# A change to a kernel

A Trainium2 kernel in raw Bass. Each change is traced through the code before it is run; then its result is given, and at the end why.

## The inputs

From the reference program:

~~~python
D_MODEL = 1024
BATCH = 1
SEQ = 512
DEPTH = 2
GRID_W = 64
CTX_LEN = 256
HEAD_DIM = 64
D_MIX = D_MODEL
W_SC = D_MIX // 4
W_CF = D_MIX // 4
W_GA = D_MIX // 4
W_WA = D_MIX - W_SC - W_CF - W_GA
N_HEADS_GA = W_GA // HEAD_DIM
N_KV_GA = N_HEADS_GA // 2
N_HEADS_WA = W_WA // HEAD_DIM
N_KV_WA = N_HEADS_WA // 2
SC_WIDTH = 3
CF_WIDTH = 31
WINDOW = 128
BLOCK = 128
ROPE_THETA = 10000.0
N_GROUPS = 4
N_PER_GROUP = 8
N_EXPERTS = N_GROUPS * N_PER_GROUP
TOP_K = 2
D_EXPERT = D_MODEL // 2
MOE_BLOCK = 128
NORM_EPS = 1e-6
NEG = -1e30
PROJ_SIZES = (W_SC, W_SC, W_SC, 2 * W_CF,
              W_GA, N_KV_GA * HEAD_DIM, N_KV_GA * HEAD_DIM,
              W_WA, N_KV_WA * HEAD_DIM, N_KV_WA * HEAD_DIM)
D_IN = sum(PROJ_SIZES)
kernel_name = 'hybrid_head_group_flow_block'
_drawn_inputs = setup_inputs
def setup_inputs(seed: int = 0) -> dict:
    key = jax.random.key(seed)
    ks = iter(jax.random.split(key, 27))
    L, D = DEPTH, D_MODEL
    def nrm(shape, scale):
        return jax.random.normal(next(ks), shape, jnp.float32) * scale
    def gain(shape):
        return 1.0 + nrm(shape, 0.05)
    return {
        'x': nrm((BATCH, SEQ, D), 1.0),
        'c': nrm((BATCH, D), 1.0),
        'ctx': nrm((BATCH, CTX_LEN, D), 1.0),
        'c_ctx': nrm((D,), 1.0),
        'mod_w': nrm((L, D, 6 * D), 0.5 * D ** -0.5),
        'mod_b': nrm((L, 6 * D), 0.02),
        'norm1_g': gain((L, D)),
        'norm2_g': gain((L, D)),
        'w_in': nrm((L, D, D_IN), D ** -0.5),
        'conv_a_w': nrm((L, SC_WIDTH, W_SC), SC_WIDTH ** -0.5),
        'conv_b_w': nrm((L, CF_WIDTH, W_CF), CF_WIDTH ** -0.5),
        'conv_b_b': nrm((L, W_CF), 0.02),
        'ln_b_g': gain((L, W_CF)),
        'ln_b_b': nrm((L, W_CF), 0.02),
        'qn_c_g': gain((L, HEAD_DIM)),
        'kn_c_g': gain((L, HEAD_DIM)),
        'qn_d_g': gain((L, HEAD_DIM)),
        'kn_d_g': gain((L, HEAD_DIM)),
        'sink_d': nrm((L, N_HEADS_WA), 0.5),
        'w_out': nrm((L, D_MIX, D), D_MIX ** -0.5),
        'rg_w': nrm((L, D, N_GROUPS), D ** -0.5),
        'rg_b': nrm((L, N_GROUPS), 0.01),
        're_w': nrm((L, D, N_EXPERTS), D ** -0.5),
        're_b': nrm((L, N_EXPERTS), 0.01),
        'e_gate': nrm((L, N_EXPERTS, D, D_EXPERT), D ** -0.5),
        'e_up': nrm((L, N_EXPERTS, D, D_EXPERT), D ** -0.5),
        'e_down': nrm((L, N_EXPERTS, D_EXPERT, D), D_EXPERT ** -0.5),
    }
def setup_inputs(seed=0):
    import zlib
    import numpy as np
    out = dict(_drawn_inputs(seed))
    spreads = {}
    factors = {'ctx': 2.824,
     'conv_b_b': 7.803,
     'ln_b_g': 5.269,
     'ln_b_b': 8.0,
     'qn_c_g': 8.0,
     'kn_c_g': 8.0,
     'qn_d_g': 8.0,
     'kn_d_g': 8.0,
     'sink_d': 8.0,
     'rg_b': 52.759,
     're_b': 6.211}
    for name, (base, spread) in spreads.items():
        noise = np.random.default_rng([zlib.crc32(name.encode()), seed]).standard_normal(out[name].shape)
        drawn = base * np.exp(spread * noise) if base else spread * noise
        out[name] = __import__('jax').numpy.asarray(drawn.astype(out[name].dtype))
    for name, factor in factors.items():
        out[name] = (out[name] * factor).astype(out[name].dtype)
    return out
~~~

## The kernel

This version passes the check below. Parts that the changes do not touch are left out, as marked.

~~~python
from contextlib import ExitStack
import concourse.bass as bass
from concourse import mybir
F32 = mybir.dt.float32
I32 = mybir.dt.int32
U32 = mybir.dt.uint32
ACT = mybir.ActivationFunctionType
ALU = mybir.AluOpType
AX = mybir.AxisListType
P = 128
D = 1024
KD = D // P
S = 512
C = 256
DEPTH = 2
XT, CT = S // P, C // P
NT = XT + CT
TOK = S + C
HD = 64
# ... lines 20 to 22 left out
NE = NG * NPG
DE = 512
B = 64
# ... lines 26 to 31 left out
CONST = {}
# ... lines 33 to 36 left out
    CONST[_name] = (_at, _width)
    _at += _width
N_CONST = _at
# ... lines 40 to 47 left out
SLOTS = 6
SLOT = 4096
QKV_UNITS = 2 * NT
# ... lines 51 to 69 left out
def chunk_of(layer, step):
# ... lines 71 to 73 left out
    if kind == "conv":
        first = 768 if n >= 6 else 512 if n >= 4 else 0
# ... lines 76 to 80 left out
        if chunk_of(layer, step) not in chunks:
# ... lines 82 to 85 left out
HELD = 3
PIECES = [(kind, third) for third in range(HELD) for kind in KINDS]
# ... lines 88 to 100 left out
    before = sum(chunks_in(m, slot) + pieces_in(m, slot) for m in range(layer))
# ... lines 102 to 105 left out
def hybrid_flow_block(nc, x, ctx_tokens, conditions, consts, smalls, rows, w_mod, w_in, w_out, w_router,
                      e_gate, e_up, e_down, out):
    stack = ExitStack()
    with stack:
        def sb(name, shape, dt=F32):
            return stack.enter_context(nc.sbuf_tensor(name, shape, dt))
        def sem(name):
            return stack.enter_context(nc.semaphore(name))
        def sems(name):
            return [sem(f"{name}{layer}") for layer in range(DEPTH)]
# ... lines 116 to 118 left out
        mod_vec = [nc.dram_tensor(f"mod_vec{l}", (2, 4 * D), F32, kind="Internal").ap() for l in range(DEPTH)]
        ring = sb("ring", [P, SLOTS, SLOT])
        xres = sb("xres", [P, NT, D])
        r1 = sb("r1", [P, 6144])
        r2 = sb("r2", [P, 6144])
        r3 = sb("r3", [P, 6144])
        const = sb("const", [P, N_CONST])
        small = sb("small", [P, DEPTH, N_SMALL])
        row = sb("row", [P, DEPTH, N_ROW])
        cond = sb("cond", [P, KD, 32])
        mod_row = sb("mod_row", [P, 512])
        mod = sb("mod", [P, DEPTH, 2 * KD, 2])
        mod_in = sb("mod_in", [P, 256])
        amp = sb("amp", [P, 2, KD])
# ... lines 133 to 138 left out
        inverse = mod_row[:, 0:2 * P].rearrange("p (b n) -> p b n", b=2)
        inv_rows = mod_row[:, 2 * P:3 * P]
        stat = sb("stat", [P, 4, 4])
        nsink = sb("nsink", [P, DEPTH, 4])
        router_w = sb("router_w", [P, KD, NG + NE])
        h1T = r1[:, :].rearrange("p (i k t) -> p i k t", i=NT, k=KD)
        kT_pad = r1[:, 0:3072].rearrange("p (g kv t) -> p g kv t", g=2, kv=2)
        prob = r1[:, 3072:4608].rearrange("p (b n) -> p b n", b=2)
        probT = r1[:, 4608:6144].rearrange("p (b n) -> p b n", b=2)
        h2T = r1[:, 0:2048].rearrange("p (b k t) -> p b k t", b=2, k=KD)
        h2_tok = r1[:, 2048:4096].rearrange("p (b n) -> p b n", b=2)
        scratch = r1[:, 4096:5120].rearrange("p (b n) -> p b n", b=2)
        catT = r2[:, :].rearrange("p (k t) -> p k t", k=8)
        glu_w = 15 + S + 15 + C + 15
        glu = r2[:, 3072:3072 + 2 * glu_w].rearrange("p (i t) -> p i t", i=2)
# ... lines 154 to 160 stand in the diff
        hid = r2[:, 5376:5632]
        hidT = r2[:, 5632:5888].rearrange("p (j h t) -> p j h t", j=2, h=2)
        y_rows = r3[:, 4608:5120]
        xn = r3[:, :].rearrange("p (i n) -> p i n", i=NT)
        v_tok = r3[:, 0:1536].rearrange("p (i n) -> p i n", i=NT)
        qT = r3[:, 1536:4608].rearrange("p (i t) -> p i t", i=4)
        kT = r3[:, 4608:6144].rearrange("p (i t) -> p i t", i=2)
        cx_w = 1 + S + 1 + C + 1
        cx = r3[:, 1536:1536 + 2 * cx_w].rearrange("p (i t) -> p i t", i=2)
        conv_a = r3[:, 4608:6144].rearrange("p (i t) -> p i t", i=2)
        g1_b = r3[:, 0:2048].rearrange("p (j n) -> p j n", j=2)
        amp2_b = r3[:, 2048:4096].rearrange("p (j n) -> p j n", j=2)
        sh2_b = r3[:, 4096:6144].rearrange("p (j n) -> p j n", j=2)
        g2_rows = r1[:, 4096:5120].rearrange("p (j n) -> p j n", j=2)
        g2_block = r1[:, 5120:5632]
        y_pair = [v.rearrange("p (c n) -> p c n", c=2) for v in (
            r1[:, 0:2048], r1[:, 2048:4096], r2[:, 0:2048], r2[:, 2048:4096], r2[:, 4096:6144], r3[:, 4096:6144])]
        def part(first, *dims):
# ... lines 179 to 190 stand in the diff
        def sml(layer, name):
# ... lines 192 to 197 stand in the diff
        list_context = sb("list_context", [P, MAXB + 1])
        idx_gather = sb("idx_gather", [P, 1], U32)
        idx_scatter = sb("idx_scatter", [P, 1], U32)
        gates = sb("gates", [P, 2, NT])
        ps = stack.enter_context(nc.psum_tensor("ps", [P, 8, 512], F32))
        ps_flat = ps[:, :, :].rearrange("p b n -> p (b n)")
        consts_in = sem("consts_in")
        rows_in = sem("rows_in")
        slot_in = [sem(f"slot_in{s}_") for s in range(HELD * len(KINDS))]
        vec = sem("vector_step")
        act_step = sem("scalar_step")
        cond_ready = sem("cond_ready")
        mod_psum = sems("mod_psum")
        mod_rows, mod_turned, mod_ready = sem("mod_rows"), sem("mod_turned"), sem("mod_ready")
        xn_ready = sem("xn_ready")
        rms_std = sems("rms_std")
        h1_psum, h1_act, h1_vec = sem("h1_psum"), sem("h1_act"), sem("h1_vec")
        conv_psum, conv_act, conv_mul = sems("conv_psum"), sem("conv_act"), sem("conv_mul")
        pads_ready = sem("pads_ready")
        qkv_psum, qk_square, qk_sums, qk_stds = sem("qkv_psum"), sem("qk_square"), sem("qk_sums"), sem("qk_stds")
        qk_scaled, qk_ready, qkT_psum, qkT_ready = sem("qk_scaled"), sem("qk_ready"), sem("qkT_psum"), sem("qkT_ready")
        conv_done, ln_psum, ln_centred, ln_sq = sems("conv_done"), sem("ln_psum"), sem("ln_centred"), sem("ln_sq")
        ln_stds, ln_rstds, ln_done = sems("ln_stds"), sems("ln_rstds"), sems("ln_done")
        s_psum, neg_max, exp_done, sink_exp = sems("s_psum"), sems("neg_max"), sems("exp_done"), sems("sink_exp")
        pT_psum, pT_ready, o_psum, o_ready = sems("pT_psum"), sems("pT_ready"), sems("o_psum"), sems("o_ready")
# ... lines 223 to 226 left out
        mod_stored, mod_loaded, mod_summed, mod_vec_ready = (sem("mod_stored"), sem("mod_loaded"), sem("mod_summed"),
                                                             sem("mod_vec_ready"))
        out_psum, out_read, x_mid = sems("out_psum"), sems("out_read"), sems("x_mid")
        h2_ready, h2_stored = sems("h2_ready"), sems("h2_stored")
        h2T_psum, h2T_ready, logit_psum = sems("h2T_psum"), sems("h2T_ready"), sems("logit_psum")
        router_in = sem("router_in")
        route_exp = sems("route_exp")
        chosen, rank_psum, onehots, list_psum, route_done = (sems("chosen"), sems("rank_psum"), sems("onehots"),
                                                             sems("list_psum"), sems("route_done"))
        idx_copied, gathered, scattered = sems("idx_copied"), sems("gathered"), sems("scattered")
        gate_psum, up_psum, silu_ready, hid_ready = sems("gate_psum"), sems("up_psum"), sems("silu_ready"), sems("hid_ready")
        xgT_psum, xgT_ready, hidT_psum, hidT_ready = sems("xgT_psum"), sems("xgT_ready"), sems("hidT_psum"), sems("hidT_ready")
        hidT_second = sems("hidT_second")
        y_psum, y_ready = sems("y_psum"), sems("y_ready")
        tile_in = [sem(f"tile_in{i}_") for i in range(NT)]
# ... lines 242 to 247 stand in the diff
            return NT if layer == 0 else XT
        def streams_of(layer):
            return [(0, 0, S), (1, S, C)][:2 if layer == 0 else 1]
        def key_tiles(layer, group, i):
            if i >= XT:
                return 0, 0
            return (0, XT) if group == 0 else (max(i - 1, 0), min(i + 2, XT))
        def score_bank(u):
            return 2 - u % 2 * 2
        def early_tiles(layer):
            return tiles_of(layer) - 2
        def units_of(layer):
            return [(i, g, kv, r) for i in range(tiles_of(layer)) for g in range(2) for kv in range(2) for r in range(2)]
        def is_full(layer, i):
            return layer == 0 or i < XT
# ... lines 263 to 269 left out
        def bc_list(layer):
            return [(n, dst, j) for n, (_, dst) in enumerate(VECTORS) for j, _, _ in streams_of(layer)]
# ... lines 272 to 287 left out
        def slot_ap(slot):
            return ring[:, slot, :] if slot < SLOTS else late_slots[slot - SLOTS]
        def piece_ap(layer, kind, third):
            return slot_ap(piece_slot(layer, kind, third)).rearrange("p (k n) -> p k n", k=4 if kind == "down" else 8)
        @block.sync
        def _(sp):
            sp.dma_start(const[:, :], consts).then_inc(consts_in, 16)
            sp.dma_start(small[:, :, :], smalls.rearrange("l p n -> p l n")).then_inc(consts_in, 16)
            sp.dma_start(cond[:, :, :], conditions).then_inc(consts_in, 16)
            for i in range(NT):
                src = x[0, i * P:(i + 1) * P, :] if i < XT else ctx_tokens[0, (i - XT) * P:(i - XT + 1) * P, :]
                sp.dma_start(xres[:, i, :], src).then_inc(tile_in[i], 16)
            matrices = {"mod": w_mod, "w_in": w_in, "w_out": w_out}
            def used(layer, j):
# ... lines 302 to 304 left out
                if kind == "w_in":
                    return {768: (conv_psum[m], 4), 0: (conv_psum[m], 8), 512: (conv_psum[m], 10),
                            1280: (qkv_psum, QKV_UNITS * m + NT), 1792: (qkv_psum, QKV_UNITS * m + 2 * NT)}[a]
                return out_psum[m], tiles_of(m) * (a // 512 + 1)
            def load_chunk(layer, j):
                kind, m, a, width = CHUNKS[layer][j]
                src = matrices[kind][m][D * a:D * (a + width)].rearrange("(p n) -> p n", p=P)
                slot = chunk_slot(layer, j)
                sp.dma_start(ring[:, slot, 0:KD * width], src).then_inc(slot_in[slot], 16)
            experts_of = {"gate": e_gate, "up": e_up, "down": e_down}
            def load_piece(layer, kind, third, e):
# ... lines 316 to 325 stand in the diff
                load_piece(layer, "down", third, e)
            def broadcasts(layer, first, end, signal):
                done = bc_ready[signal][layer]
                for b in range(first, end):
                    n, dst, j = bc_list(layer)[b]
                    src = mod_vec[layer][j:j + 1, n * D:(n + 1) * D]
                    if dst is g2_rows:
                        sp.dma_start(dst[0:HD, j, :], src[:, 0:512].partition_broadcast(HD)).then_inc(done, 16)
                        sp.dma_start(dst[HD:P, j, :], src[:, 512:D].partition_broadcast(HD)).then_inc(done, 16)
                    else:
                        sp.dma_start(dst[:, j, :], src.partition_broadcast(P)).then_inc(done, 16)
            def blocks_up_to(e):
                return sp.value_load(blk_table[0:1, bass.ds(e + 1, 1)], min_val=1, max_val=MAXB)
            for layer in range(DEPTH):
                n_chunks = len(CHUNKS[layer])
                for j in range(n_chunks):
                    if j >= SLOTS:
                        sp.wait_ge(*used(layer, j - SLOTS))
                    elif layer:
                        kind, third = PIECES[j]
                        if kind == "gate":
                            end = blocks_up_to(NE // HELD * HELD + third)
                        sp.wait_ge({"gate": gate_psum, "up": up_psum, "down": y_psum}[kind][layer - 1], end)
                        if j == 1:
                            for i in range(tiles_of(layer - 1)):
                                sp.wait_ge(tile_in[i], 16 * (layer + 1))
                    load_chunk(layer, j)
                    if layer == 0 and j == MOD_FIRST:
                        for m in range(DEPTH):
                            sp.dma_start(row[:, m, :], rows[m].partition_broadcast(P)).then_inc(rows_in, 16)
                tiles = tiles_of(layer)
                for n, (kind, third) in enumerate(PIECES):
                    if n < SLOTS:
                        sp.wait_ge(*used(layer, n_chunks + n - SLOTS))
# ... lines 360 to 384 stand in the diff
                pe.wait_ge(slot_in[chunk_slot(layer, j)], 16 * chunk_turn(layer, j))
            def mod_sums(n):
                wait_chunk(0, chunk_index(0, ("mod", n)))
                if n >= 2:
                    pe.wait_ge(mod_rows, n - 1 if n <= MOD_CONV else n)
                w = chunk_ap(0, chunk_index(0, ("mod", n)))
                for k in range(2):
                    for g in range(4):
                        mm = pe.matmul(ps[32 * g:32 * g + 32, mod_bank(n), :], cond[:, 2 * g + k, :], w[:, 2 * g + k, :],
                                       start=(k == 0), stop=(k == 1), tile_position=(0, 32 * g))
                mm.then_inc(mod_psum[n // 12], 1)
            def mod_turn(n):
                pe.wait_ge(mod_rows, n + 1)
                for t in range(4):
                    at = 8 * turned_before(n) + 2 * t
                    mm = pe.matmul(ps[:, turned_bank(n), at:at + 2], mod_row[:, t * P:(t + 1) * P], cst("select"),
                                   start=True, stop=True)
                mm.then_inc(mod_turned, 1)
            def h1_transposes(layer, first, end):
                for i in range(first, end):
                    pe.wait_ge(xn_ready, NT * layer + i + 1)
# ... lines 406 to 408 left out
                    for k in range(KD):
                        at = i % 2 * 1024 + k * P
                        mm = pe.transpose(ps_flat[:, at:at + P], xn[:, i, k * P:(k + 1) * P], ident)
                    mm.then_inc(h1_psum, 1)
# ... lines 413 to 417 left out
            def conv_projection(layer, ct):
                _, _, first, _ = chunk_of(layer, ("conv", ct))
# ... lines 420 to 430 left out
                for j, t0, tn in streams_of(layer):
                    for k in range(KD):
                        if layer == 0 and at == 0 and j == 0:
                            h1_slice_ready(k)
                        mm = pe.matmul(ps[:, (ct % 2) * 2 + j, 0:tn], w[:, k, col:col + P],
                                       h1T[:, t0 // P:(t0 + tn) // P, k, :], start=(k == 0), stop=(k == KD - 1))
                mm.then_inc(conv_psum[layer], 1)
            def qk_transposes(layer, u):
                i = u % NT
                pe.wait_ge(qk_ready, QKV_UNITS * layer + u + 1)
                if u >= 2:
                    pe.wait_ge(qkT_ready, QKV_UNITS * layer + u - 1)
# ... lines 443 to 448 left out
            def qkv_projection(layer, u):
# ... lines 450 to 456 left out
                if u >= 2:
                    pe.wait_ge(qk_scaled, QKV_UNITS * layer + u - 1)
# ... lines 459 to 461 left out
                for k in range(KD):
                    mm = pe.matmul(ps[:, 4 + u % 2, c0:512], h1T[:, i, k, :], chunk_ap(layer, n)[:, k, c0:512],
                                   start=(k == 0), stop=(k == KD - 1))
                mm.then_inc(qkv_psum, 1)
                if u >= (1 + QKV_AHEAD if layer else 1):
                    qk_transposes(layer, u - 1)
            def ln_sums(layer, which):
                if which == 0:
                    pe.wait_ge(conv_done[layer], 2 * len(streams_of(layer)))
                else:
                    pe.wait_ge(ln_sq, 2 * layer + 2)
                    for t in range(tiles_of(layer)):
                        for i in range(2):
                            mm = pe.matmul(ps[:, 2, t:t + 1], square[:, i, t * P:(t + 1) * P], ones[:, 0:1],
                                           start=(i == 0), stop=(i == 1))
                    mm.then_inc(ln_psum, 1)
                    return
                for j, t0, tn in streams_of(layer):
                    for i in range(2):
                        mm = pe.matmul(ps[:, 2 + j, 0:tn], ones, catT[:, 2 + i, t0:t0 + tn], start=(i == 0), stop=(i == 1))
                mm.then_inc(ln_psum, 1)
            def ln_spread(layer):
                pe.wait_ge(ln_rstds[layer], 1)
                for t in range(tiles_of(layer)):
                    mm = pe.transpose(ps_flat[:, 1024 + t * P:1024 + (t + 1) * P],
                                      ln_rstd[:, t:t + 1].to_broadcast([P, P]), ident)
                mm.then_inc(ln_psum, 1)
# ... lines 489 to 508 left out
            def attend(layer, u, unit, last_pT):
                i, group, kv, r = unit
                a, b = key_tiles(layer, group, i)
                tiles = list(range(a, b)) + list(range(XT, NT))
# ... lines 513 to 516 left out
                for n in range(len(tiles)):
                    at = 512 - w + n * P
                    mm = pe.transpose(ps_flat[:, 2048 + at:2048 + at + P], prob[:, u % 2, at:at + P], ident)
                mm.then_inc(pT_psum[layer], 1)
            def weigh(layer, pair, unit):
                i, group, kv, _ = unit
                a, b = key_tiles(layer, group, i)
                tiles = list(range(a, b)) + list(range(XT, NT))
                w = (b - a) * P
                pe.wait_ge(pT_ready[layer], 2 * pair + 2)
                if pair >= 2:
                    pe.wait_ge(o_ready[layer], pair - 1)
                for n, t in enumerate(tiles):
                    at = 512 - w + n * P
                    for r in range(2):
                        mm = pe.matmul(ps[r * HD:(r + 1) * HD, 6 + pair % 2, 0:P],
# ... lines 533 to 537 left out
            def attention(layer):
                units = units_of(layer)
                pe.wait_ge(qkT_ready, QKV_UNITS * layer + NT)
                pe.wait_ge(ln_centred, 3 * layer + 3)
                scores(layer, 0, units[0])
                if layer == 0:
                    pe.wait_ge(mod_ready, 3)
                    pe.wait_ge(mod_rows, 12 * DEPTH)
                scores(layer, 1, units[1])
                pe.wait_ge(qk_scaled, QKV_UNITS * layer + QKV_UNITS)
# ... lines 548 to 557 left out
                pe.wait_ge(o_ready[layer], len(units) // 2)
                return last_pT
            def h2_transposes(layer, i):
                pe.wait_ge(h2_ready[layer], i + 1)
                if i >= 1:
                    pe.wait_ge(h2T_ready[layer], i)
                for k in range(KD):
                    mm = pe.transpose(ps_flat[:, 2048 + k * P:2048 + (k + 1) * P], h2_tok[:, i % 2, k * P:(k + 1) * P], ident)
                mm.then_inc(h2T_psum[layer], 1)
            def logits(layer, i):
# ... lines 568 to 570 left out
                for k in range(KD):
                    mm = pe.matmul(ps[:, 6 if i < early_tiles(layer) else 7, i * 36:(i + 1) * 36], h2T[:, i % 2, k, :], router_w[:, k, :],
                                   start=(k == 0), stop=(k == KD - 1))
                mm.then_inc(logit_psum[layer], 1)
            def out_projection(layer):
                tiles = tiles_of(layer)
                n0 = [c[0] for c in CHUNKS[layer]].index("w_out")
                for u in range(2 * tiles):
# ... lines 579 to 586 left out
                    for k in range(8):
                        mm = pe.matmul(ps[:, u % 2, :], catT[:, k, i * P:(i + 1) * P], w[:, k, :],
                                       start=(k == 0), stop=(k == 7))
                    mm.then_inc(out_psum[layer], 1)
# ... lines 591 to 594 left out
                logits(layer, tiles - 2)
                h2_transposes(layer, tiles - 1)
                logits(layer, tiles - 1)
            def ranks(layer):
                tiles = tiles_of(layer)
                picked = part(0, NT, NE)
                earlier = part(1354, NT, NE)
                total = part(1546, NE)
                early = early_tiles(layer)
                for n, (a, b) in enumerate(((0, early), (early, tiles))):
                    pe.wait_ge(chosen[layer], n + 1)
                    pe.matmul(ps[:, 0, a * NE:b * NE], cst("before"), picked[:, a:b, :], start=True, stop=False)
                    pe.matmul(ps[:, 0, a * NE:b * NE], ones, earlier[:, a:b, :], start=False, stop=True)
                pe.matmul(ps[:, 1, 0:NE], ones, total, start=True, stop=True).then_inc(rank_psum[layer], 1)
            def lists(layer):
# ... lines 610 to 616 stand in the diff
                def in_transpose(j):
                    return pe.transpose(ps[:, 4, j * P:(j + 1) * P], xg[:, j * P:(j + 1) * P], ident)
                def in_transposes():
                    for j in range(3):
                        in_transpose(j)
                    in_transpose(3).then_inc(xgT_psum[layer], 1)
                def side_by_side(bank, width, x, w, k, first, last):
                    for g in range(2):
                        mm = pe.matmul(ps[g * B:(g + 1) * B, bank, 0:width], x, w[:, k, g * width:(g + 1) * width],
                                       start=(k == first), stop=(k == last), tile_position=(0, g * B))
                    return mm
# ... lines 628 to 643 stand in the diff
                            mm = side_by_side(1, DE // 2, xgT[:, k % 4, k // 4, :], up, k, 0, KD - 1)
                        mm.then_inc(up_psum[layer], 1)
                        pe.wait_ge(gathered[layer], 16 * q + 32)
                        for j in range(3):
                            in_transpose(j)
                        for j in range(2):
                            pe.wait_ge(hid_ready[layer], 2 * q + j + 1)
                            pe.transpose(ps[:, 2 + 3 * j, 0:P], hid[:, j * P:(j + 1) * P], ident).then_inc(hidT_psum[layer], 1)
                            if j == 0:
                                in_transpose(3).then_inc(xgT_psum[layer], 1)
                        pe.wait_ge(y_ready[layer], q + 1)
                        weights_in("down", third, turn)
                        pe.wait_ge(hidT_ready[layer], q + 1)
                        for k in (0, 2):
                            side_by_side(3, D // 2, hidT[:, 0, k // 2, :], down, k, 0, 3)
                        pe.wait_ge(hidT_second[layer], q + 1)
                        for k in (1, 3):
                            mm = side_by_side(3, D // 2, hidT[:, 1, k // 2, :], down, k, 0, 3)
                        mm.then_inc(y_psum[layer], 1)
                pe.wait_ge(gathered[layer], 16)
                in_transposes()
                with pe.Fori(0, NE // HELD) as turn:
# ... lines 666 to 672 stand in the diff
                turned = None
                started = False
                for kind, n in steps_before_attention(layer):
                    if kind != "mod" and not started:
                        if turned is not None:
# ... lines 678 to 710 left out
                pe.wait_ge(route_done[layer], 1)
                experts(layer)
        @block.vector
        def _(ve):
# ... lines 715 to 745 left out
            def scale_tokens(layer, i):
# ... lines 747 to 749 left out
                nc.vector.tensor_scalar(xn[:, i, :], xres[:, i, :], rstd[:, i:i + 1], None,
                                        ALU.mult).then_inc(xn_ready, 1)
# ... lines 752 to 800 left out
            def conv_a_group(layer):
# ... lines 802 to 810 left out
                for i in range(2):
                    ve.wait_ge(conv_mul, 2 * layer + i + 1)
                    for tap in range(TAPS_A):
                        for j, t0, tn in streams_of(layer):
                            src = cx[:, i, t0 + j + tap:t0 + j + tap + tn]
                            dst = conv_a[:, i, t0:t0 + tn]
# ... lines 817 to 834 left out
            def conv_b_tap(layer, tap):
                w = sml(layer, "conv_b")
                ns = len(streams_of(layer))
                for i in range(2):
                    if tap:
                        settle(0 if tap == TAPS_B - 1 else ns)
                    for j, t0, tn in streams_of(layer):
                        src = glu[:, i, t0 + 15 * j + tap:t0 + 15 * j + tap + tn]
                        dst = catT[:, 2 + i, t0:t0 + tn]
# ... lines 844 to 854 left out
            def square_sums(layer, u):
                c0, h0 = (0, 0) if is_full(layer, u % NT) else (256, 4)
                ve.wait_ge(qk_square, QKV_UNITS * layer + u + 1)
                nc.vector.tensor_reduce(qk_sum[:, h0:6], qk_tmp[:, c0:384].rearrange("p (h d) -> p h d", d=HD),
                                        AX.X, ALU.add).then_inc(qk_sums, 1)
            def rotate(layer, u):
# ... lines 861 to 866 left out
                ve.wait_ge(qk_stds, QKV_UNITS * layer + u + 1)
                own(nc.vector.reciprocal(qk_rstd[:, h0:6], qk_std[:, h0:6]))
                settle()
                if u >= 1:
                    ve.wait_ge(qkT_psum, QKV_UNITS * layer + u)
# ... lines 872 to 882 left out
                ve.wait_ge(qk_scaled, QKV_UNITS * layer + u + 1)
# ... lines 884 to 888 left out
                if i >= XT:
                    ins.then_inc(qk_ready, 1)
# ... lines 891 to 893 left out
                cos = cst("cos")[:, i * HD:(i + 1) * HD]
# ... lines 895 to 904 left out
                nc.vector.tensor_tensor(qk[:, :], qk[:, :], qk_tmp[:, :], ALU.add).then_inc(qk_ready, 1)
            def store_qk(layer, u):
                group, i = divmod(u, NT)
                ve.wait_ge(qkT_psum, QKV_UNITS * layer + u + 1)
# ... lines 909 to 956 left out
            def pair_out(layer, pair, unit):
# ... lines 958 to 961 left out
                nc.vector.tensor_tensor(catT[:, 4 + 2 * group + kv, i * P:(i + 1) * P], ps[:, 6 + pair % 2, 0:P],
                                        inv_rows[:, :], ALU.mult).then_inc(o_ready[layer], 1)
# ... lines 964 to 978 left out
            def residual(layer, u):
                tiles = tiles_of(layer)
# ... lines 981 to 986 left out
                if u >= 2:
                    ve.wait_ge(x_mid[layer], u - 1)
                nc.vector.tensor_tensor(scratch[:, u % 2, :], ps[:, u % 2, :], g1_b[:, j, cols], ALU.mult).then_inc(out_read[layer], 1)
                ve.wait_ge(out_read[layer], u + 1)
                nc.vector.tensor_tensor(xres[:, i, cols], xres[:, i, cols], scratch[:, u % 2, :], ALU.add).then_inc(x_mid[layer], 1)
            def norm2(layer, i):
# ... lines 993 to 1004 left out
                nc.vector.tensor_tensor(h2_tok[:, i % 2, :], h2_tok[:, i % 2, :], sh2_b[:, j, :],
                                        ALU.add).then_inc(h2_ready[layer], 1)
            def route_parts(layer):
                t = tiles_of(layer)
                return {"logit": part(192, NT, NG + NE), "tmp": part(408, NT, NE), "one": (part(600, NT, NE), part(792, NT, NE)),
                        "g_one": part(984, NT, NG), "g_tmp": part(1008, NT, NG), "best": part(1032, NT),
                        "index": part(1038, NT), "top": (part(1044, NT), part(1050, NT)), "ask": part(1062, NT, NG + 1),
                        "picked": part(0, NT, NE), "earlier": part(1354, NT, NE), "total": part(1546, NE)}
            def choose(layer, a, b):
# ... lines 1014 to 1023 left out
                def wide(v, n):
                    return v.unsqueeze(2).to_broadcast([P, t, n])
                def over_tiles(v, n):
                    return v.unsqueeze(1).to_broadcast([P, t, n])
                def first_best(values, names, n, best_, hot, work):
# ... lines 1029 to 1031 left out
                    settle()
                    own(nc.vector.tensor_scalar(work, work, -1000.0, 1000.0, ALU.mult, ALU.add))
                    settle()
                    own(nc.vector.tensor_tensor(work, work, over_tiles(names, n), ALU.add))
                    settle()
                    own(nc.vector.tensor_reduce(index, work, AX.X, ALU.min))
# ... lines 1038 to 1043 stand in the diff
                settle()
                first_best(glog, cst("slot")[:, 0:NG], NG, best, g_one, g_tmp)
                own(nc.vector.tensor_tensor(ask[:, :, 0:NG], glog, wide(best, NG), ALU.subtract))
                own(nc.vector.tensor_scalar(g_one, g_one, -1.0, -NEG, ALU.add, ALU.mult))
                settle()
                for i in range(t):
                    own(nc.vector.tensor_tensor(elog[:, i, :].rearrange("p (g e) -> p g e", g=NG),
                                                elog[:, i, :].rearrange("p (g e) -> p g e", g=NG),
                                                g_one[:, i, :].unsqueeze(2).to_broadcast([P, NG, NPG]), ALU.add))
# ... lines 1053 to 1069 left out
                nc.vector.tensor_tensor(ask[:, :, NG:NG + 1], top[1].unsqueeze(2), top[0].unsqueeze(2),
                                        ALU.subtract).then_inc(chosen[layer], 1)
            def route(layer):
                t = tiles_of(layer)
                parts = route_parts(layer)
                best = part(1032, NT)[:, 0:t]
                p_grp = part(1056, NT)[:, 0:t]
                answer = part(1092, NT, NG + 1)[:, 0:t, :]
                rank = part(1130, NT, NE)[:, 0:t, :]
                sizes = part(1322, NE).bitcast(I32)
                blocks = part(1738, NE)
                ends = part(1770, NE)
                starts = part(1802, NE)
                zeros = part(1834, NE)
                dest = part(1870, 2, NT)[:, :, 0:t]
                dest_q = part(1882, 2, NT)[:, :, 0:t]
                dest_r = part(1894, 2, NT)[:, :, 0:t]
# ... lines 1087 to 1097 stand in the diff
                    own(nc.vector.tensor_scalar(value[:, c, :], cst("token")[:, 0:t], float(c * t * P), None, ALU.add))
                ve.wait_ge(rank_psum[layer], 1)
                own(nc.vector.tensor_scalar(sizes, ps[:, 1, 0:NE], 1.0, float(B - 1), ALU.max, ALU.add))
                settle()
                own(nc.vector.tensor_scalar(sizes, sizes, 6, None, ALU.arith_shift_right))
                settle()
# ... lines 1104 to 1109 left out
                own(nc.vector.scalar_tensor_tensor(out=rank, in0=starts.unsqueeze(1).to_broadcast([P, t, NE]), scalar=float(B),
# ... lines 1111 to 1113 left out
                own(nc.vector.tensor_tensor(spread, both, rank.unsqueeze(1).to_broadcast([P, 2, t, NE]), ALU.mult))
                settle()
                own(nc.vector.tensor_reduce(dest, spread, AX.X, ALU.add))
# ... lines 1117 to 1120 left out
                own(nc.vector.tensor_scalar(int_a, int_a, B - 1, None, ALU.bitwise_and))
# ... lines 1122 to 1125 left out
                for a in range(2 * t):
                    c, i = divmod(a, t)
                    own(nc.vector.tensor_scalar(hot_r[:, a, :], cst("slot"), dest_r[:, c, i:i + 1], None, ALU.is_equal))
                    nc.vector.tensor_scalar(hot_q[:, a, :], cst("slot")[:, 0:B], dest_q[:, c, i:i + 1], value[:, c, i:i + 1],
# ... lines 1130 to 1134 left out
                own(nc.vector.tensor_scalar(best.unsqueeze(2), answer[:, :, NG:NG + 1], 1.0, None, ALU.add))
                settle()
                own(nc.vector.tensor_tensor(best, best, p_grp, ALU.mult))
                settle()
                own(nc.vector.reciprocal(gates[:, 0, 0:t], best))
# ... lines 1140 to 1148 stand in the diff
                settle()
                own(nc.vector.scalar_tensor_tensor(out=twice, in0=ps[:, 2, 0:B], scalar=2.0, in1=empty, op0=ALU.mult, op1=ALU.add))
                settle()
                own(nc.vector.scalar_tensor_tensor(out=list_gather[:, 0:MAXB + 2], in0=twice[:, 0:MAXB + 2], scalar=half2[:, 0:1],
                                                   in1=second[:, 0:MAXB + 2], op0=ALU.add, op1=ALU.add))
                nc.vector.tensor_scalar(list_scatter[:, 0:MAXB + 1], twice[:, 0:MAXB + 1], half2[:, 0:1], None,
                                        ALU.add).then_inc(route_done[layer], 1)
                if layer == 0:
                    own(nc.vector.tensor_tensor(empty, twice, second, ALU.add))
                    settle()
                    own(nc.vector.tensor_scalar(list_context[:, 0:MAXB + 1], empty[:, 0:MAXB + 1], float(2 * S + 2), None, ALU.is_ge))
                settle()
            def experts(layer):
                blocks = ve.value_load(blk_table[0:1, NE:NE + 1], min_val=1, max_val=MAXB)
                def turn_in():
                    nc.vector.tensor_copy(xgT[:, :, :, :].rearrange("p j h t -> p (j h t)"),
# ... lines 1165 to 1202 left out
            def combine(layer, i):
                y = y_pair[i]
                ve.wait_ge(tile_in[i], 16 * (layer + 2))
                nc.vector.scalar_tensor_tensor(out=xres[:, i, :], in0=y[:, 0, :], scalar=gates[:, 0, i:i + 1],
                                               in1=xres[:, i, :], op0=ALU.mult, op1=ALU.add).then_inc(y_added[layer], 1)
                ve.wait_ge(y_added[layer], i + 1)
                nc.vector.scalar_tensor_tensor(out=xres[:, i, :], in0=y[:, 1, :], scalar=gates[:, 1, i:i + 1],
                                               in1=xres[:, i, :], op0=ALU.mult, op1=ALU.add).then_inc(x_done[layer], 1)
            ve.wait_ge(consts_in, 48)
            for layer in range(DEPTH):
# ... lines 1213 to 1247 left out
                tiles = tiles_of(layer)
# ... lines 1249 to 1261 left out
        def _(ac):
# ... lines 1263 to 1310 left out
            def mod_sums(n):
# ... lines 1312 to 1316 left out
                nc.scalar.copy(mod_row[:, :], ps[:, mod_bank(n), :]).then_inc(mod_rows, 1)
            def conv_copies(layer, tiles):
                for ct in tiles:
# ... lines 1320 to 1323 left out
                    for j, t0, tn in streams_of(layer):
                        src = ps[:, i * 2 + j, 0:tn]
# ... lines 1326 to 1334 left out
            def qkv_copies(layer, u):
# ... lines 1336 to 1339 left out
                ac.wait_ge(qkv_psum, QKV_UNITS * layer + u + 1)
# ... lines 1341 to 1343 left out
                if u >= 1:
                    ac.wait_ge(qk_ready, QKV_UNITS * layer + u)
                nc.scalar.activation(qk_tmp[:, c0:384], ps[:, 4 + u % 2, c0:384], ACT.Square).then_inc(qk_square, 1)
                ac.wait_ge(qk_sums, QKV_UNITS * layer + u + 1)
# ... lines 1348 to 1391 left out
            def pad_keys(layer, group):
                ac.wait_ge(qkT_ready, QKV_UNITS * layer + NT * (group + 1))
# ... lines 1394 to 1396 left out
            def attention(layer):
                units = units_of(layer)
                ac.wait_ge(rows_in, 32)
                ac.wait_ge(qkv_psum, QKV_UNITS * layer + QKV_UNITS)
# ... lines 1401 to 1410 left out
            def norm2(layer, i):
                tiles = tiles_of(layer)
                ac.wait_ge(x_mid[layer], tiles + i + 1)
# ... lines 1414 to 1424 left out
            def experts(layer):
                ac.wait_ge(route_done[layer], 1)
                blocks = ac.value_load(blk_table[0:1, NE:NE + 1], min_val=1, max_val=MAXB)
                def gate():
# ... lines 1429 to 1433 left out
                ac.wait_ge(gate_psum[layer], 1)
                gate()
                second_half(0)
                with ac.Fori(1, blocks) as q:
                    ac.wait_ge(gate_psum[layer], q + 1)
# ... lines 1439 to 1443 left out
                ac.wait_ge(gathered[layer], 16 * blocks + 32)
# ... lines 1445 to 1450 left out
            for layer in range(DEPTH):
# ... lines 1452 to 1479 left out
                tiles = tiles_of(layer)
# ... lines 1481 to 1490 left out
        def _(po):
            count = po.alloc_register("count")
            count_in = po.alloc_register("count_in")
            def clear_keys(layer):
                po.wait_ge(qkv_psum, QKV_UNITS * layer + NT + 3)
# ... lines 1496 to 1498 left out
            for layer in range(DEPTH):
                tiles = tiles_of(layer)
                if layer:
                    po.wait_ge(logit_psum[layer - 1], tiles_of(layer - 1))
# ... lines 1503 to 1505 left out
                else:
                    for n in MOD_ROWS:
# ... lines 1508 to 1511 left out
                        for j in range(2):
                            po.dma_start(mod_part[n // 12][:, j, at:at + 512], mod_row[j:P:32, :]).then_inc(mod_stored, 16)
# ... lines 1514 to 1522 left out
                for i in range(tiles):
                    po.wait_ge(h2_ready[layer], i + 1)
# ... lines 1525 to 1528 left out
                po.wait_ge(route_done[layer], 1)
                def gather(q):
                    nc.gpsimd.tensor_copy(idx_gather[:, :], list_gather[:, bass.ds(q, 1)]).then_inc(idx_copied[layer], 1)
                def gather_go():
                    po.indirect_dma_start(out=xg, out_offset=None, in_=h2_dram[layer],
                                          in_offset=bass.IndirectOffsetOnAxis(ap=idx_gather[:, 0:1], axis=0),
                                          bounds_check=2 * tiles * P - 1, oob_is_err=False).then_inc(gathered[layer], 16)
                def scatter(q):
                    nc.gpsimd.tensor_copy(idx_scatter[:, :], list_scatter[:, bass.ds(q, 1)]).then_inc(idx_copied[layer], 1)
                def scatter_go():
                    po.indirect_dma_start(out=y_dram[layer], in_=y_rows, in_offset=None,
                                          out_offset=bass.IndirectOffsetOnAxis(ap=idx_scatter[:, 0:1], axis=0),
                                          bounds_check=4 * tiles * P - 1, oob_is_err=False).then_inc(scattered[layer], 16)
# ... lines 1542 to 1570 left out
                po.wait_ge(gathered[layer], count_in)
                if layer == DEPTH - 1:
                    for i in range(tiles):
                        po.wait_ge(x_done[layer], i + 1)
                        po.dma_start(out[0, i * P:(i + 1) * P, :], xres[:, i, :]).then_inc(out_stored, 16)
            po.wait_ge(out_stored, 16 * XT)
# ... lines 1577 to 1624 left out
    for layer in range(DEPTH):
# ... lines 1626 to 1655 left out
~~~

## The check

Each version is built for the chip and then run in the instruction-level simulator with its race detector on. The run must end, and the outputs must be finite and agree with the reference within bounds. A version can fail by a data race, a semaphore race, a deadlock, NaN or inf, wrong values, a read of memory that it has not written, or a refusal by the build. The simulator fills memory that was never written with NaN and refuses most reads of bytes that still belong to an earlier tile. The race detector takes semaphore waits and drains, with what follows from them, as order. Queue order serves between TensorE's matmuls and transposes, except in the row-tile case below; on another engine it does not order a compute instruction's write after an earlier compute instruction's read, whatever the distance. It also counts as data races, when nothing orders them, two engines on one PSUM bank and 32-partition quadrant, reads included; two matmuls from different row tiles of one tiling mode into one bank and quadrant; and two Pool instructions in which different Q7 cores both read or both write the same 16 partitions, the cores being counted from each operand's start partition. A wait on an engine's compute instruction covers its earlier compute instructions. Most reads of SBUF or PSUM bytes last written under another tensor's name are refused, padding included.

## Change 1, to the kernel above

~~~diff
--- before.py
+++ after.py
@@ -154,7 +154,10 @@
         square = r2[:, 3072:3072 + 1536].rearrange("p (i t) -> p i t", i=2)
         qk = r2[:, 4704:5088]
         qk_tmp = r2[:, 5088:5472]
-        late_slots = [r2[:, 0:SLOT], r1[:, 0:SLOT], r3[:, 0:SLOT]]
+        late_slots = [r2[:, 0:SLOT], r3[:, 0:SLOT], r1[:, 0:SLOT]]
+        hot_r = r2[:, 4608:6144].rearrange("p (a r) -> p a r", a=2 * NT)
+        hot_q = r1[:, 5120:5888].rearrange("p (a q) -> p a q", a=2 * NT)
+        spread_all = r2[:, 4608:4608 + 2 * NT * NE].rearrange("p (c i n) -> p c i n", c=2, i=NT)
         xg = r2[:, 4096:4608]
         xgT = r2[:, 4608:5120].rearrange("p (j h t) -> p j h t", j=4, h=2)
         silu = r2[:, 5120:5376]
@@ -179,12 +182,13 @@
             n = 1
             for d in dims:
                 n *= d
-            v = r3[:, first:first + n]
+            v = r3[:, 4096 + first:4096 + first + n]
             if len(dims) == 2:
                 v = v.rearrange("p (a b) -> p a b", a=dims[0])
             if len(dims) == 3:
                 v = v.rearrange("p (a b c) -> p a b c", a=dims[0], b=dims[1])
             return v
+        list_tmp = part(600, 3 * B + 1)
         def cst(name):
             a, n = CONST[name]
             return const[:, a:a + n]
@@ -192,6 +196,9 @@
             a, n = SMALL[name]
             return small[:, layer, a:a + n]
         ident, ones = cst("ident"), cst("ones")
+        angles_at = CONST["cos"][0]
+        last_gate = ([xres[:, XT + k // 2, k % 2 * 512:(k % 2 + 1) * 512] for k in range(4)]
+                     + [const[:, angles_at:angles_at + 512], mod_row[:, :], r1[:, 5632:6144], r1[:, 4608:5120]])
         blk_table = sb("blk_table", [1, NE + 1], I32)
         list_gather = sb("list_gather", [P, MAXB + 2], U32)
         list_scatter = sb("list_scatter", [P, MAXB + 1], U32)
@@ -242,6 +249,7 @@
         y_added, x_done, g2_ready = sems("y_added"), sems("x_done"), sems("g2_ready")
         out_stored = sem("out_stored")
         xg_cleared = sem("xg_cleared")
+        last_gate_in = sem("last_gate_in")
         def h1_count(layer, by_vector):
             return NT * layer + (0, len(H1_BY_VECTOR if by_vector else H1_BY_SCALAR))[layer]
         def tiles_of(layer):
@@ -316,10 +324,18 @@
                 src = experts_of[kind][layer, bass.ds(e, 1), :, :].rearrange("o p n -> p (o n)")
                 slot = piece_slot(layer, kind, third)
                 sp.dma_start(slot_ap(slot), src).then_inc(slot_in[slot], 16)
-            def reload(layer, third, e):
+            def load_last_gate(first, end):
+                src = e_gate[DEPTH - 1, NE - 1]
+                to = [dst[:, :] for dst in last_gate]
+                if first == 0:
+                    sp.dma_start(xres[:, XT:NT, :].rearrange("p i n -> p (i n)"), src[:, 0:4 * 512]).then_inc(last_gate_in, 16)
+                for k in range(max(first, 4), end):
+                    sp.dma_start(to[k], src[:, k * 512:(k + 1) * 512]).then_inc(last_gate_in, 16)
+            def reload(layer, third, e, last=False):
                 end = blocks_up_to(e - HELD)
-                sp.wait_ge(gate_psum[layer], end)
-                load_piece(layer, "gate", third, e)
+                if not last:
+                    sp.wait_ge(gate_psum[layer], end)
+                    load_piece(layer, "gate", third, e)
                 sp.wait_ge(up_psum[layer], end)
                 load_piece(layer, "up", third, e)
                 sp.wait_ge(y_psum[layer], end)
@@ -360,25 +376,33 @@
                     elif n == SLOTS:
                         sp.wait_ge(out_psum[layer], 2 * tiles)
                     elif n == SLOTS + 1:
+                        sp.wait_ge(h2_ready[layer], tiles)
+                    else:
                         sp.wait_ge(logit_psum[layer], tiles)
                         sp.wait_ge(h2_stored[layer], 16 * tiles)
-                    else:
-                        sp.wait_ge(route_done[layer], 1)
-                        sp.wait_ge(gathered[layer], 16)
                     load_piece(layer, kind, third, third)
                     if n == 3:
                         sp.wait_ge(mod_vec_ready, 16 * (layer + 1))
                         sp.wait_ge(o_psum[layer], len(units_of(layer)) // 2)
                         broadcasts(layer, 0, bc_before(layer, "sh2"), "g1")
                         broadcasts(layer, bc_before(layer, "sh2"), bc_before(layer, "g2"), "norm2")
+                    if n == 3 and layer == DEPTH - 1:
+                        sp.wait_ge(xn_ready, NT * DEPTH)
+                        sp.wait_ge(qk_ready, QKV_UNITS * DEPTH)
+                        sp.wait_ge(o_ready[layer], len(units_of(layer)) // 2)
+                        load_last_gate(0, KD - 1)
+                    if n == SLOTS and layer == DEPTH - 1:
+                        sp.wait_ge(x_mid[layer], 2 * tiles)
+                        load_last_gate(KD - 1, KD)
                     if n == SLOTS:
                         sp.wait_ge(x_mid[layer], 2 * tiles)
                         broadcasts(layer, bc_before(layer, "g2"), len(bc_list(layer)), "g2")
+                sp.wait_ge(route_done[layer], 1)
                 with sp.Fori(1, NE // HELD) as turn:
                     for third in range(HELD):
                         reload(layer, third, HELD * turn + third)
                 for third in range(NE % HELD):
-                    reload(layer, third, NE // HELD * HELD + third)
+                    reload(layer, third, NE // HELD * HELD + third, layer == DEPTH - 1 and third == NE % HELD - 1)
         @block.tensor
         def _(pe):
             def wait_chunk(layer, j):
@@ -610,7 +634,7 @@
                 n = 2 * tiles_of(layer)
                 for a in range(n):
                     pe.wait_ge(onehots[layer], a + 1)
-                    mm = pe.matmul(ps[:, 2, 0:B], part(2048, 12, 2 * B)[:, a, :], part(3584, 12, B)[:, a, :],
+                    mm = pe.matmul(ps[:, 2, 0:B], hot_r[:, a, :], hot_q[:, a, :],
                                    start=(a == 0), stop=(a == n - 1))
                 mm.then_inc(list_psum[layer], 1)
             def experts(layer):
@@ -628,16 +652,23 @@
                 def weights_in(kind, third, turn):
                     first = 16 * piece_turn(layer, kind, third)
                     pe.wait_ge(slot_in[piece_slot(layer, kind, third)], first + 16 * turn)
-                def expert(third, turn):
+                def expert(third, turn, last=False):
                     gate, up, down = [piece_ap(layer, kind, third) for kind in KINDS]
                     e = HELD * turn + third
+                    own_gate = layer == DEPTH - 1 and last
                     first = pe.value_load(blk_table[0:1, bass.ds(e, 1)], min_val=0, max_val=MAXB)
                     end = pe.value_load(blk_table[0:1, bass.ds(e + 1, 1)], min_val=1, max_val=MAXB)
                     with pe.Fori(first, end) as q:
                         pe.wait_ge(xgT_ready[layer], q + 1)
-                        weights_in("gate", third, turn)
+                        if own_gate:
+                            pe.wait_ge(last_gate_in, 16 * 5)
+                        else:
+                            weights_in("gate", third, turn)
                         for k in range(KD):
-                            mm = side_by_side(0, DE // 2, xgT[:, k % 4, k // 4, :], gate, k, 0, KD - 1)
+                            if own_gate:
+                                mm = side_by_side(0, DE // 2, xgT[:, k % 4, k // 4, :], last_gate[k].unsqueeze(1), 0, -k, KD - 1 - k)
+                            else:
+                                mm = side_by_side(0, DE // 2, xgT[:, k % 4, k // 4, :], gate, k, 0, KD - 1)
                         mm.then_inc(gate_psum[layer], 1)
                         weights_in("up", third, turn)
                         for k in range(KD):
@@ -666,7 +697,7 @@
                     for third in range(HELD):
                         expert(third, turn)
                 for third in range(NE % HELD):
-                    expert(third, NE // HELD)
+                    expert(third, NE // HELD, third == NE % HELD - 1)
             pe.wait_ge(consts_in, 48)
             pe.wait_ge(cond_ready, 1)
             for layer in range(DEPTH):
@@ -1038,6 +1069,7 @@
                     settle()
                     own(nc.vector.tensor_tensor(hot, wide(index, n), over_tiles(names, n), ALU.is_equal))
                     settle()
+                ve.wait_ge(h2_ready[layer], tiles_of(layer))
                 ve.wait_ge(logit_psum[layer], b)
                 own(nc.vector.tensor_tensor(logit, ps[:, 6 if a == 0 else 7, a * 36:b * 36].rearrange("p (i n) -> p i n", n=36),
                                             over_tiles(row[:, layer, 4 * HD + 4:N_ROW], NG + NE), ALU.add))
@@ -1087,11 +1119,9 @@
                 int_a = part(1906, 2, NT).bitcast(I32)[:, :, 0:t]
                 int_b = part(1918, 2, NT).bitcast(I32)[:, :, 0:t]
                 value = part(1930, 2, NT)[:, :, 0:t]
-                hot_r = part(2048, 12, 2 * B)
-                hot_q = part(3584, 12, B)
                 both = part(600, 2, NT, NE)[:, :, 0:t, :]
-                spread = part(2048, 2, NT, NE)[:, :, 0:t, :]
-                half2 = part(4544, 1)
+                spread = spread_all[:, :, 0:t, :]
+                half2 = list_tmp[:, 3 * B:3 * B + 1]
                 own(nc.vector.memset(zeros, 0.0))
                 own(nc.vector.tensor_scalar(half2, cst("half"), -2.0, None, ALU.add))
                 for c in range(2):
@@ -1140,9 +1170,9 @@
                 settle()
                 own(nc.vector.tensor_tensor(gates[:, 1, 0:t].unsqueeze(2), gates[:, 0, 0:t].unsqueeze(2),
                                             answer[:, :, NG:NG + 1], ALU.mult))
-                empty = part(4352, B)
-                second = part(4416, B)
-                twice = part(4480, B)
+                empty = list_tmp[:, 0:B]
+                second = list_tmp[:, B:2 * B]
+                twice = list_tmp[:, 2 * B:3 * B]
                 ve.wait_ge(list_psum[layer], 1)
                 own(nc.vector.tensor_scalar(empty, ps[:, 2, 0:B], 0.0, 16384.0, ALU.is_equal, ALU.mult))
                 own(nc.vector.tensor_scalar(second, ps[:, 2, 0:B], float(t * P + 1), float(-2 * t * P), ALU.is_ge, ALU.mult))
~~~

### Trace

1. The hunks in order.
 a. `late_slots` becomes [r2, r3, r1] 0:4096; new views `hot_r` r2[4608:6144], `hot_q` r1[5120:5888], `spread_all` r2[4608:4992].
 b. `part` moves from r3[first] to r3[4096+first]; `list_tmp` = part(600,193).
 c. `last_gate`: four half rows of xres tiles XT..NT-1, const angles, mod_row, r1[5632:6144], r1[4608:5120].
 d. New semaphore `last_gate_in`.
 e. `load_last_gate`; `reload` with `last`.
 f. sp waits: n==7 on h2_ready, n==8 on logits and h2_stored; `load_last_gate` calls; a route_done wait before reloads.
 g. pe `lists` operands; `expert` with `own_gate`.
 h. `choose` gains a wait on h2_ready for all tiles.
 i. `route` views moved.

2. Sizes. NE = 32, NPG = 8, NG = 4, B = 64. hot_r: 1536 = 12*128, r = 128. hot_q: 768 = 12*64. spread_all: 2*6*32 = 384. All divide evenly. `part` offsets must stay below 2048 in r3[4096:6144]: the largest printed is part(1930,2,NT), ending 1942. list_tmp ends at 793. All fit in r3.

3. Does `part` clash with r3 users? It covers r3[4096:6144], which is sh2_b = r3[4096:6144] and y_pair[5] = r3[4096:6144]; y_rows = r3[4608:5120]. sh2_b is read by `norm2` on the vector engine up to h2_ready = tiles. Whether late norm2 tiles still need sh2_b when the first `choose` writes part(192..) (early = tiles-2) depends on the call order. The added `ve.wait_ge(h2_ready[layer], tiles_of(layer))` stands on the vector queue. If `choose(layer, 0, early)` is called before norm2 of the last tiles on that queue, the vector engine would wait for its own later increments. The call order is in the vector loop, lines 1249 to 1261, left out. Closer evidence is needed.

4. Why are there two chooses? `early_tiles` = tiles-2, and the logits go to bank 6 for i < early and bank 7 for the rest; the split gives the vector engine a bank to read while TensorE writes the other. `choose(0, early)` waits `logit_psum >= early`. TensorE's order ends `logits(tiles-2)`, `h2_transposes(tiles-1)`, `logits(tiles-1)`. The PE needs h2_ready = i+1 for transposes only. A call of choose after all norm2 calls still gains from the split, because the last two tiles' transposes and logits follow norm2. Is it possible that choose(0, early) was placed between norm2 calls? The old part lay at r3[0:...]: g1_b = r3[0:2048] and amp2_b = r3[2048:4096]. Old choose wrote part(0..1546), inside g1_b only, read by residual. That is dead after x_mid = 2*tiles. So in the old layout no norm2 ordering was needed, and an interleaved call would be legal there; the new wait would then self-block if interleaved. The wait sits inside choose after the nested function, so author placed it where the hazard is real: part's first printed write, logit, follows it. On the vector engine a WAR on sh2_b by its own norm2 needs a semaphore, since queue order does not serve; so the wait is meaningful even after all norm2 calls. The deciding call order is left out.

5. The evidence on interleaving continues. h2_tok has two buffers: norm2(i) waits for h2T_psum of i-2 and h2_stored. The PE's logits(i) wait for h2T_ready from the copying engine. If vector's copies are part of h2T_ready, or not, that stands in lines left out. For layer 1, tiles = 4, early = 2. choose(0,2) waits logit_psum >= 2. Nothing printed forces a position before norm2(tiles-1), and the name "early" fits either. The question stays open on the printed lines.

6. r3[0:4096] as slot 7 (piece n = 7). The load follows h2_ready >= tiles: the vector's amp2_b reads and the earlier g1_b reads (residual, x_mid) precede it on the same engine, so a wait on h2_ready covers them. Other readers of r3[0:4096] (v_tok, qT) precede through o_psum and out_psum, already waited for. The old `part` is gone from there. Closed.

7. r1[0:4096] as slot 8, n = 8. It holds h2T, read by logits (logit_psum = tiles), and h2_tok, read by transposes and by the h2_stored DMA; both are waited for. y_pair[0..1] at the layer's end follow the experts. Slot 6, r2[0:4096], is catT after out_psum. All three pieces: n=6 gate third 2, n=7 up 2, n=8 down 2. The down piece now sits in r1, up in r3. piece_slot maps by index; combine's y_pair loads run behind scattered, in lines left out. y_pair[0], [1] in r1 (down 2's slot), [5] spans r3[4096:6144], no late slot. These were all late-slot regions before, and the swap keeps the set; y_pair reads need scattered, which follows the last matmuls.

8. hot_r at r2[4608:6144]. It covers xgT, silu, hid and hidT, also catT columns to 6144, which all end with out_psum; the chain logits → chosen carries that. xg = r2[4096:4608] is outside. After `lists`, xgT is written by the vector at turn_in after gathered; reads of hot_r by PE end at list_psum, which the vector waited for. ScalarE silu waits for gate_psum, later still. y_pair[4] = r2[4096:6144] belongs to the previous layer's combine, long over. Spread shares hot_r's start: reduce dest, then settles stand before hot_r's writes. Closed.

9. hot_q at r1[5120:5888]. g2_block = r1[5120:5632] and last_gate[6] = r1[5632:6144], last_gate[7] = r1[4608:5120]; g2_rows = r1[4096:5120].
 hot_q's last 256 columns, r1[5632:5888], overlap last_gate[6]. In layer 1, t = 4, so a runs 0..7, 8*64 = 512 columns: r1[5120:5632]. It ends exactly where last_gate[6] starts. In layer 0, a reaches 11, but last_gate is loaded only in layer 1. Closed. g2_block is written by gating in experts, after route.

10. last_gate[7] = r1[4608:5120] against g2_rows = [4096:5120], viewed (j, 512): j=0 is 4096:4608, j=1 is 4608:5120. In layer 1 streams_of is only j=0, so j=1 is free. scratch = r1[4096:5120] is used by residual to x_mid = 2*tiles, and `load_last_gate(7,8)` waits for that. norm2 might use scratch in left-out lines (Square on ScalarE, x_mid tiles+i+1); the code for its output is not printed. Order of y_pair: r1 only to 4096. Fine.

11. last_gate[0..3]: xres tiles 4, 5. In layer 1 are these used? scale_tokens for all NT, counted by xn_ready NT*DEPTH = 12, waited for. combine(0, 4..5) wrote them in layer 0, read by layer 1's scale. Other readers, such as the ScalarE norm1 squares, precede rstd and xn. Destination is 2*1024 = 2048 columns, source 0:2048. last_gate[4]: const cos at 512 columns; cos/sin are read by rotate for i<XT; qk_ready = 24 covers them; CONST widths are left out (cos is NT or XT tiles × 64: XT*64 = 256 and sin 256 gives 512 if adjacent). last_gate[5]: mod_row, aliasing inverse and inv_rows; o_ready = 16 covers pair_out. inverse is read earlier by PE, preceding pair_out. last_gate[6] r1[5632:6144] in probT, read before o_psum, waited for. Count: 1 + k=4,5,6 = 4 DMAs, plus k=7: 5, and 16*5 matches the wait. Only the full total is waited for, so shared increments are safe.

12. Does the out write or combine touch xres XT..? Layer 1 tiles = 4; no.

13. `NE % HELD` = 32 % 3 = 2: thirds 0, 1; e = 30, 31; last e = 31 = NE-1. The gate source `e_gate[1, 31]` sliced as 2D [P, 4096], matching "o p n". `rearranged side_by_side(x, w=last_gate[k].unsqueeze(1), k=0, first=-k, last=KD-1-k)`: start when 0 == -k, that is k=0; stop when KD-1-k = 0, k=7. w[:, 0, g*256:...] correct. `weights_in("gate")` is skipped; the later turn counts concern only layer 1, which is last. `up` and `down` still reload third 1. In Fori zero iterations never occur for sizes (max 1).

14. g2 broadcast after n=6: g2_rows written after x_mid. In `sp.wait_ge(route_done)` before reloads: route_done is incremented by the vector, which needs logits; no loads beyond n=8 feed it. No cycle. It matters for xg loads? The old wait on `gathered` stood, with route_done, before the n=8 load into r3[0:4096], over the old `part`; xg (r2) lies outside it.

15. part in r3[4096:6144] against y_rows r3[4608:5120]: y_rows written after route by experts; part(600) list_tmp at 4696:4889 is read by the end of route, final settle. The vector writes y_rows itself after that settle. In layer 1, r3 4608:6144 (conv_a, kT) ends before. list_tmp against `both` (600) and answer (1092): both is read to value masks before lists, and half2 at part(792), written first at route start: 600+192 = 792, which is the first element of one[1] = part(792,6,32). `both = part(600,2,NT,NE)` covers 600:984, including 792! half2 is written as `cst("half") - 2` at route's start, then `both` is read in `spread = both * rank`. Element 792 is top-1 one-hot, tile 0, expert 0. half2 overwrites it on every partition.

16. Following this: half is a per-partition offset, so half2 = half−2, not a one-hot 0/1. For layer 0, dest[:,1,tile 0] = Σ spread gains (half2)*rank[tile 0, expert 0] in place of hot*rank. That shifts each second-choice destination of tile 0 by a multiple of expert 0's rank (rank ≥ 0, starts[0]=0, plus earlier count). Is both written again after half2? choose wrote one before route; no printed line between half2's write and `spread` writes it. The last choose, `own`ed and settled, is before. Rank for expert 0 equals the count of earlier picks, perhaps minus a term; for tile 0 tokens it runs 0 up to a handful. half2's values are nonzero (−2 or near). So dest is wrong for most tile-0 tokens once the count is positive, giving collisions and lost rows.

17. Forecast: the self-wait in choose rests on unseen order; the half2 overlap is certain on every schedule that reaches route. Misplaced destinations stay finite or drop; wrong rows follow. An unwritten y row would be a possible second symptom.

Verdict before the run: it gives wrong values (chance of passing: 9 in 100).

### Result

The version produced NaN or inf.

~~~text
NonfiniteError: y_dram0 has 80896 nan elements, 30.859375%
~~~

## Trying a fix

Steps 15 and 16 found it: `half2`, column 792, overwrites second choice, tile 0, expert 0 inside `both`. Shifted destinations likely leave lists short, hence unwritten rows, the 80896 nan elements (30.859375%) of `y_dram0`. The repair needs a column outside 600:984; 2047 follows every printed part.

~~~diff
--- before.py
+++ after.py
@@ -1122,5 +1122,5 @@
                 both = part(600, 2, NT, NE)[:, :, 0:t, :]
                 spread = spread_all[:, :, 0:t, :]
-                half2 = list_tmp[:, 3 * B:3 * B + 1]
+                half2 = part(2047, 1)
                 own(nc.vector.memset(zeros, 0.0))
                 own(nc.vector.tensor_scalar(half2, cst("half"), -2.0, None, ALU.add))
~~~

`both` stays intact until `spread` is reduced, and `half2` lives to the list writes in r3[6143], inside `sh2_b`, whose reads end with the wait on `h2_ready`. The other three list views are written only after `list_psum`, when `both` is dead. The run got as far as `y_dram0`, so the self-wait of `choose` did not block layer 0. Left-out readers of the `last_gate` homes in layer 1 and a left-out part at 2047 remain the risks. Chance of passing: 82 in 100.

The patched version passed the check.

The pass confirms that the overlap was the fault; the patched version was not run on a chip. The reported count and percentage imply 262144 elements, the size of one tile's `y_pair` (128 by 2 by 1024), so the percentage is probably of one read and not of all of `y_dram0`; the loads are left out. The patch cures it with no added wait and keeps the whole change, leaving the last column of `list_tmp` unused. No other printed `part` uses column 2047, but that no left-out line uses it while `half2` is live is inferred. Writing `half2` after `spread` is reduced would likely serve too, if no left-out line reads `both` later.

## Why change 1 failed

The code's own offsets decide: a scratch value must not be written over a view that is still to be read. A wait would not help, since `half2` is written before `both` is read on the same engine. Before the change `half2` was `part(4544, 1)`, clear of `both`. By that arithmetic a chip would misroute tokens too, reading whatever the unscattered rows hold (not run).

The trace in hindsight. Steps 15 and 16 reached the overlap; step 17 took the wrong symptom: "Misplaced destinations stay finite or drop", with an unwritten row as only "a possible second symptom". A token whose list entry is lost gets no scatter into its row, and the check fills unwritten memory with NaN. `combine` uses `y[:, 1, :]` for every token, so the rows must be read from `y_dram0` first. Those loads, and part of the index arithmetic by which a shifted destination loses its entry, are left out, so this link is inferred. So NaN precedes any comparison of the outputs.

Step 15's name "top-1 one-hot" for element 792 is ambiguous; the element lies in `one[1]`, the second choice, as step 16 has it. Step 2's "All fit in r3" checked only the outer bound, not overlaps between live parts.

Steps 3 to 5 left the new wait in `choose` open as a possible self-wait. The patched version keeps that wait and passes, so the wait does not block the vector queue.

To carry over. When scratch views are repacked into a smaller area, compare each offset range with every view still live at its first write, down to the one-element tail. When a fault loses scattered rows that are later read in full, expect NaN from unwritten memory before wrong values in this simulator.
